# A change to a kernel

A Trainium2 kernel in raw Bass. Each change is traced through the code before it is run; then its result is given, and at the end why.

## The inputs

From the reference program:

~~~python
D_MODEL = 1024
BATCH = 1
SEQ = 128
DEPTH = 4
DEC_BATCH = 1
DEC_SEQ = 512
PAST_LEN = 128
GRID_W = 64
N_MIXERS = 3
N_LAYERS_A = (DEPTH + 2) // 3
N_LAYERS_B = (DEPTH + 1) // 3
N_LAYERS_C = DEPTH // 3
N_MOD = 6
D_FF = 4 * D_MODEL
DEEPNORM_ALPHA = (2.0 * DEPTH) ** 0.25
DEEPNORM_BETA = (8.0 * DEPTH) ** -0.25
LN_EPS = 1e-5
RW_HEAD = 64
RW_HEADS = D_MODEL // RW_HEAD
RW_DECAY_RANK = 64
RW_ICL_RANK = 64
RW_GATE_RANK = 128
RW_GN_EPS = 64e-5
AT_HEAD = 64
AT_HEADS = D_MODEL // AT_HEAD
AT_KV_HEADS = AT_HEADS // 4
Q_BLOCK = 128
ROPE_THETA = 10000.0
DN_HEADS = 8
DN_HEAD_K = D_MODEL // DN_HEADS
DN_HEAD_V = D_MODEL // DN_HEADS
DN_CONV = 3
DN_CHUNK = 64
kernel_name = 'hybrid_dit_rwkv7_gqa_gdn_step'
~~~

The reference program's inputs, by name, type and shape:

~~~text
x_prompt: float32 [1, 128, 1024]
x_sample: float32 [1, 512, 1024]
state_rwkv: float32 [1, 2, 2, 16, 64, 64]
cache_k: float32 [1, 1, 128, 4, 64]
cache_v: float32 [1, 1, 128, 4, 64]
state_delta: float32 [1, 1, 2, 8, 128, 128]
c: float32 [1, 1024]
c_ctx: float32 [1024]
w_mod: float32 [4, 1024, 6144]
b_mod: float32 [4, 6144]
ln_g: float32 [4, 2, 1024]
ln_b: float32 [4, 2, 1024]
w_fc1: float32 [4, 1024, 4096]
w_fc2: float32 [4, 4096, 1024]
rw_mu: float32 [2, 6, 1024]
rw_wrkv: float32 [2, 3, 1024, 1024]
rw_w0: float32 [2, 2, 1024]
rw_w1: float32 [2, 2, 1024, 64]
rw_w2: float32 [2, 2, 64, 1024]
rw_a0: float32 [2, 2, 1024]
rw_a1: float32 [2, 2, 1024, 64]
rw_a2: float32 [2, 2, 64, 1024]
rw_g1: float32 [2, 1024, 128]
rw_g2: float32 [2, 128, 1024]
rw_kk: float32 [2, 1024]
rw_ka: float32 [2, 1024]
rw_rk: float32 [2, 16, 64]
rw_gn_g: float32 [2, 1024]
rw_gn_b: float32 [2, 1024]
rw_wo: float32 [2, 1024, 1024]
at_wqkv: float32 [1, 1024, 1536]
at_qn: float32 [1, 64]
at_kn: float32 [1, 64]
at_wo: float32 [1, 1024, 1024]
dn_win: float32 [1, 1024, 4128]
dn_conv: float32 [1, 3, 3072]
dn_alog: float32 [1, 2, 8]
dn_dtb: float32 [1, 2, 8]
dn_ng: float32 [1, 128]
dn_wo: float32 [1, 1024, 1024]
~~~

## The kernel

This version passes the check below. Parts that the changes do not touch are left out, as marked.

~~~python
from contextlib import ExitStack, contextmanager
import concourse.bass as bass
import numpy as np
from concourse import mybir
F32 = mybir.dt.float32
F32R = mybir.dt.float32r
I32 = mybir.dt.int32
ACT = mybir.ActivationFunctionType
ALU = mybir.AluOpType
AX = mybir.AxisListType
P = 128
D = 1024
DEPTH = 4
NB = D // P
LAT, CTX = 512, 128
T = LAT + CTX
# ... lines 17 to 26 left out
RW_HEADS, DN_HEADS = 16, 8
AT_HEADS, AT_KV, HD = 16, 4, 64
# ... lines 29 to 33 left out
TT = 2 * T
NCHUNK = T // C
# ... lines 36 to 76 left out
def phase(nc, *names):
    made, all_of = {}, []
    assert len(set(names)) == len(names)
    for name in names:
        key, _, n = name.partition(":")
        sems = [nc.alloc_semaphore(unique(f"{key}_{m}")) for m in range(int(n or 1))]
        made[key] = sems if n else sems[0]
        all_of += sems
    yield made
    nc.clear_and_free_semaphores(all_of)
    nc.all_engine_barrier()
@contextmanager
def buffers(nc):
    with ExitStack() as stack:
        count = [0]
        def sb(name, *shape, dt=F32):
            return stack.enter_context(nc.sbuf_tensor(unique(name), [P, *shape], dt))
        def banks(n):
            return [stack.enter_context(nc.psum_tensor(unique(f"bank{b}"), [P, 512], F32)) for b in range(n)]
        yield sb, banks
# ... lines 97 to 101 left out
    return dram[bass.ds(n, 1)].rearrange("a p n -> p (a n)")
def blocks(dram):
# ... lines 104 to 202 stand in the diff
        for c, (hs, xs) in enumerate(((H_LAT, S_LAT), (H_CTX, S_CTX))):
            last = nc.vector.tensor_scalar(g.h[:, b, hs], g.x[:, b, xs], g.mods[:, scale + b, c:c + 1],
# ... lines 205 to 215 stand in the diff
UNITS = 4
def ring_buffers(sb):
    return (sb("ring", 2, NB, 2 * P), *(sb(n, 2, NB, 2 * P, dt=F32R) for n in ("ring_hi", "ring_lo")))
class Splitter:
    def __init__(self, nc, s, sb, w, held=None):
        self.nc, self.s, self.w = nc, s, w
        self.raw, self.hi, self.lo = held or ring_buffers(sb)
    def load(self, sp, i, per, n):
        sp.wait_ge(self.s["wl_ready"], at(i, per, n + 1))
        sp.dma_start(self.raw[:, n % 2].rearrange("p k n -> p (k n)"),
                     slab(self.w, i * per + n)).then_inc(self.s["w_loaded"][n % 2], 16)
# ... lines 227 to 245 left out
    def product(self, acc, n, m, k, x_hi, x_lo, first, end):
# ... lines 247 to 254 left out
def projection(nc, g, w, n_pairs, keep):
    PER = 2
    n_pass = n_pairs // PER
    names = SPLIT_SEMS
    with buffers(nc) as (sb, banks), phase(nc, *names) as s:
        ring = Splitter(nc, s, sb, w)
        x_hi, x_lo = (sb(n, NB, T, dt=F32R) for n in ("src_hi", "src_lo"))
        bank = banks(8)
        acc = [(bank[2 * u], bank[2 * u + 1]) for u in range(UNITS)]
        with nc.Block() as block:
            @block.sync
            def _(sp):
                ring.load_first(sp, FRONT)
                ring.load_first(sp, BACK)
                ring.load(sp, 0, PER, 1)
                with sp.Fori(1, n_pass) as i:
                    for n in range(PER):
                        ring.load(sp, i, PER, n)
# ... lines 273 to 295 left out
            def _(act):
# ... lines 297 to 303 left out
                def block_(i, more):
                    for n in range(PER):
                        if n < PER - 1 or more:
                            ring.upper(act, i, PER, n + 1)
                        for m in range(2):
                            u = 2 * n + m
                            act.wait_ge(s["mm_done"], at(i, UNITS, u + 5))
                            row = keep[:, bass.ds(i * UNITS + u, 1), :].rearrange("p o t -> p (o t)")
# ... lines 312 to 318 left out
            def _(dve):
                def lower(b):
                    dve.wait_ge(s["hi_ready"], b + 1)
                    for ap, cols in token_parts(g.h, b):
                        last = nc.vector.tensor_tensor(x_lo[:, b, cols], ap, x_hi[:, b, cols].bitcast(F32), ALU.subtract)
                    last.then_inc(s["src_ready"], 1)
                dve.sem_inc(s["wl_ready"], 2)
                for b in range(NB):
                    lower(b)
                    if b in (2, 3):
                        ring.rest_first(dve, (FRONT, BACK)[b - 2])
                def block_(i, more):
                    for n in range(PER):
                        if n < PER - 1 or more:
                            ring.rest(dve, i, PER, n + 1)
                with dve.Fori(0, n_pass - 1) as i:
                    block_(i, True)
                block_(n_pass - 1, False)
QUARTER = HALF // 4
# ... lines 338 to 343 stand in the diff
def half_of(h):
    return slice(h * HALF, (h + 1) * HALF)
# ... lines 346 to 355 left out
def slab_done(n):
    if n < OUT_SLABS:
# ... lines 358 to 368 stand in the diff
        raw, w_hi, w_lo = sb("ring", 2, NB, 2 * P), *(sb(n, SLOTS_W, NB, 2 * P, dt=F32R) for n in ("ring_hi", "ring_lo"))
        stage, choice = sb("stage", 4, HALF), sb("choice", 4, P)
        dev, mean_row = sb("deviation", 2, QUARTER), sb("mean_row", 2, QUARTER)
# ... lines 372 to 377 stand in the diff
        into = ((mod_at(layer, 4), mod_at(layer, 3)), nxt)
        col = [V_LN + (layer * 2 + sub) * 2 * NB for sub in (-1, 0, 1)]
# ... lines 380 to 384 left out
        with nc.Block() as block:
            @block.sync
            def _(sp):
# ... lines 388 to 390 left out
                def next_slab(dram, i, n, k):
                    if k is not None:
                        sp.wait_ge(s["wl_ready"], at(i, PER, k))
                    sp.dma_start(raw[:, n % 2].rearrange("p k n -> p (k n)"), slab(dram, i * PER + n)).then_inc(s["w_loaded"][n % 2], 16)
                first_slab(FRONT, s["w_half"])
                if load is not None:
                    sp.dma_start(g.h[:, 0, row_of(0)], load[0][:, half_of(0)]).then_inc(s["src_loaded"][0], 16)
                first_slab(BACK, s["w_loaded"][0])
                if load is not None:
                    for b in range(1, NB):
                        sp.dma_start(g.h[:, b, row_of(0)], load[b][:, half_of(0)]).then_inc(s["src_loaded"][b], 16)
                next_slab(wo, 0, 1, None)
                next_slab(wo, 0, 2, 1)
                if load is not None:
# ... lines 405 to 413 stand in the diff
                            if h == 1 and b >= SHARED:
                                sp.wait_ge(s["gained_too"], b - SHARED + 1)
                            else:
                                sp.wait_ge(s["gained"], NB * h + b + 1)
                            sp.dma_start(g.d["y_out"][b, :, half_of(h)], g.x[:, b, half_of(h)]).then_inc(s["stored"], 16)
                    sp.wait_ge(s["stored"], 32 * NB)
            @block.gpsimd
            def _(pool):
                if layer == 0:
                    nc.gpsimd.memset(past[0][:, 0:NB], ALPHA).then_inc(s["past_cols"], 1)
                    nc.gpsimd.memset(past[0][:, NB:2 * NB], 0.0).then_inc(s["past_cols"], 1)
                else:
                    for part in (slice(0, NB), slice(NB, 2 * NB)):
                        nc.gpsimd.tensor_scalar(past[0][:, part], g.vec[:, col[0] + part.start:col[0] + part.stop], ALPHA, None,
                                                ALU.mult).then_inc(s["past_cols"], 1)
                nc.gpsimd.tensor_scalar(past[1][:, :], g.vec[:, col[1]:col[1] + 2 * NB], ALPHA, None, ALU.mult).then_inc(s["past_cols"], 1)
# ... lines 430 to 435 stand in the diff
                        nc.gpsimd.tensor_tensor(add[sub][:, :, :], scale, wide(g.vec[:, first + NB:first + 2 * NB]), ALU.mult
                                                ).then_inc(s["next_cols"], 1)
                        pool.wait_ge(s["next_cols"], 3 * sub + 2)
                        nc.gpsimd.tensor_tensor(add[sub][:, :, :], add[sub][:, :, :], shift, ALU.add).then_inc(s["next_cols"], 1)
            @block.tensor
            def _(pe):
# ... lines 442 to 450 left out
                def spread_rows(n, rows, done):
                    h = n % 2
                    for j in range(4):
                        last = nc.tensor.matmul(spread[h][:, j * QUARTER:(j + 1) * QUARTER], choice[:, j, :], rows[:, h, :],
# ... lines 455 to 461 stand in the diff
                    h = n % 2
                    for b in range(first, stop):
# ... lines 464 to 685 left out
            def _(dve):
# ... lines 687 to 726 left out
                def scaled(n, b):
                    x = g.x[:, b, half_of(n % 2)]
                    nc.vector.tensor_tensor(x, x, spread[n % 2][:, 0:HALF], ALU.mult).then_inc(s["scaled"], 1)
                def scaled_and_lowered(n):
                    dve.wait_ge(s["rstd_spread"], n + 1)
# ... lines 732 to 736 left out
                def hidden(link, i, wn, n, m, h):
                    row, b = stage[:, wn % 4, :], 2 * n + m
                    dve.wait_ge(s["relu_out"], at(i, UNITS_H, wn + 1))
                    link(nc.vector.tensor_tensor(row, row, row, ALU.mult))
# ... lines 741 to 751 stand in the diff
                    lower(0, b)
                    if load is None and b in (2, 3):
# ... lines 754 to 781 left out
                def quarter(i, first, final):
# ... lines 783 to 791 left out
                    for n in range(2 if first else 0, PER):
                        if n + 2 < PER:
                            rest(i, n + 2)
                        elif not final:
                            rest(i + 1, n + 2 - PER)
# ... lines 797 to 805 stand in the diff
                            join_mlp(i, wn, *order[wn])
                        centred(2)
# ... lines 808 to 810 left out
                        dve.wait_ge(s["rstd_spread"], 3)
# ... lines 812 to 817 left out
                        dve.wait_ge(s["rstd_spread"], 4)
                        for b in range(NB):
                            scaled(3, b)
                        for b in range(SHARED, NB):
                            dve.wait_ge(s["scaled"], 3 * NB + b + 1)
                            for c, _, xs, hs in half_parts(1):
# ... lines 824 to 826 left out
                                else:
# ... lines 828 to 837 stand in the diff
W_COLS = 9
W_END = 3 * P + W_COLS
def low_rank(nc, g, j, low):
    names = ["loaded", "cleared", "neighbours", "shifted", "mixed", "mm_done", "evacuated"]
    with buffers(nc) as (sb, banks), phase(nc, *names) as s:
        wt = sb("low_w", 3, NB, P)
        xi = sb("low_x", 2, NB, HW)
        bank = banks(4)
        inner = slice(1, HW - 1)
        with nc.Block() as block:
            @block.sync
            def _(sp):
                sp.dma_start(wt[:, :, :, :].rearrange("p a k n -> p a (k n)"),
                             g.d["rw_low"][3 * j:3 * j + 3].rearrange("a p n -> p a n")).then_inc(s["loaded"], 16)
# ... lines 852 to 882 left out
            def _(pe):
                pe.wait_ge(s["loaded"], 16)
                for n in range(3):
                    if n >= 2:
                        pe.wait_ge(s["evacuated"], n - 1)
                    for k in range(NB):
                        pe.wait_ge(s["mixed"], NB * n + k + 1)
                        nc.tensor.matmul(bank[2 * (n % 2)][:, :], wt[:, n, k, :], xi[:, n % 2, k, H_LAT],
                                         start=(k == 0), stop=(k == NB - 1))
                        last = nc.tensor.matmul(bank[2 * (n % 2) + 1][:, 0:CTX], wt[:, n, k, :], xi[:, n % 2, k, H_CTX],
                                                start=(k == 0), stop=(k == NB - 1))
                    last.then_inc(s["mm_done"], 1)
            @block.scalar
            def _(act):
                for n, fn in enumerate((ACT.Tanh, ACT.Copy, ACT.Sigmoid)):
                    act.wait_ge(s["mm_done"], n + 1)
# ... lines 899 to 959 stand in the diff
                        pe.wait_ge(s["wl_ready"], n + 3)
                    for m in range(2):
                        u = 2 * n + m
                        pe.wait_ge(s["evacuated"], u + 1)
                        for k in range(NB):
# ... lines 965 to 970 left out
                            last = ring.product(acc[u % DEEP], n, m, k, x_hi, x_lo, k == 0, k == NB - 1)
# ... lines 972 to 991 stand in the diff
                        act.wait_ge(s["block_free"], (NB - 1) * (r - 1) + b + 1)
# ... lines 993 to 997 left out
                def evacuate(u):
                    act.wait_ge(s["mm_done"], u + 5)
                    if u >= DEEP:
                        act.wait_ge(s["stored"][u % DEEP], 16 * (u // DEEP))
                    for h in range(2):
                        last = nc.scalar.copy(stage[:, u % DEEP, h * HALF:(h + 1) * HALF], acc[u % DEEP][h][:, 0:HALF])
# ... lines 1004 to 1011 stand in the diff
                        ring.upper_first(act, FRONT)
# ... lines 1013 to 1022 left out
                for u in range(DEEP):
                    act.wait_ge(s["stored"][u], 16 * (2 * N_SLABS // DEEP))
            @block.vector
            def _(dve):
                def lower(r, b):
                    dve.wait_ge(s["hi_ready"], NB * r + b + 1)
# ... lines 1029 to 1046 stand in the diff
                        dve.wait_ge(s["src_ready"], b - 1)
                    nc.vector.scalar_tensor_tensor(src[:, b % 2, :], g.xx[:, b, :], mu_r[:, b:b + 1], g.h[:, b, :], ALU.mult,
                                                   ALU.add).then_inc(s["mixed"], 1)
# ... lines 1050 to 1055 left out
                for n in range(N_SLABS):
                    if n + 1 < N_SLABS:
                        ring.rest(dve, 0, 0, n + 1)
                    for b in range(NB):
                        if n == 0:
                            dve.wait_ge(s["mixed"], b + 1)
                            nc.vector.scalar_tensor_tensor(g.h[:, b, :], g.xx[:, b, :], mu_k[:, b:b + 1], g.h[:, b, :], ALU.mult,
                                                           ALU.add).then_inc(s["mixed_k"], 1)
                        if n == 1:
# ... lines 1065 to 1081 stand in the diff
SLOTS = PAIRS * NGROUP
ROWS = P // 2
# ... lines 1084 to 1108 left out
def pieces_before():
    count, n = {}, 0
# ... lines 1111 to 1116 left out
    first = s * 2 * C if e else LAT if s == 0 else (s - 1) * 2 * C
# ... lines 1118 to 1121 left out
    turn = pieces_before()
# ... lines 1123 to 1135 left out
        hcols, half, ka2 = sb("hcols", PAIRS, W_COLS), sb("half", PAIRS, 4), sb("ka2", PAIRS, 2)
# ... lines 1137 to 1155 left out
        rows = [slice(0, C), slice(C, P)]
# ... lines 1157 to 1178 left out
                def load(i):
                    sp.dma_start(vv[:, i % 2, 0, :], g.d["rkv"][i + 2 * NB]).then_inc(s["in_loaded"][i % 2], 16)
                    sp.dma_start(hw[:, i % 2, :], g.d["rw_head"][i + j * NB, :, 0:3 * P]).then_inc(s["in_loaded"][i % 2], 16)
                    sp.dma_start(s0[:, i % 2, :], g.d["rw_state"][i + j * NB]).then_inc(s["in_loaded"][i % 2], 16)
# ... lines 1183 to 1759 left out
QTILES = T // P
KTILES = KEYS // P
GROUPS = AT_HEADS // AT_KV
A_GAIN, A_COLS = 0, 2
TILES = GROUPS * QTILES
PAIRS = AT_HEADS // 2
# ... lines 1766 to 2000 left out
                            nc.vector.tensor_tensor(raw[:, n, :], raw[:, n, :], swap[:, n, :], ALU.add).then_inc(s["turned"], 1)
# ... lines 2002 to 2075 left out
C_END = 4 * NCHUNK
N_COLS = 10
def delta_input(nc, g, w, out):
    N_SLABS, DEEP = 16, 2
# ... lines 2080 to 2084 left out
        ring = Splitter(nc, s, sb, w)
# ... lines 2086 to 2089 left out
        rows = sb("rows", R_END)
        nb, ed = sb("neg_beta_decay", TT), sb("to_end", TT)
        tmp = ed[:, :].rearrange("p (a t) -> p a t", a=2)
        cols = sb("cols", DN_HEADS, C_END)
        rate = sb("rate", 2)
        bank = banks(8)
        acc, raw_l, raw_c, turned = [(bank[0], bank[1]), (bank[2], bank[3])], bank[4], bank[5], bank[6:8]
# ... lines 2097 to 2263 left out
                        nc.vector.tensor_scalar(nb[H8, :], rows[H8, R_EG:R_EG + TT], -1.0, None, ALU.mult).then_inc(s["scaled"], 3)
DN_PAIRS = DN_HEADS // 2
# ... lines 2266 to 2268 left out
DQ_YSUM, DQ_YSPREAD = 13, (17, 19, 23, 24)
# ... lines 2270 to 2303 left out
    work, turn = delta_turns()
# ... lines 2305 to 2315 left out
        kr, vr = sb("k_rev", 4, 2, 2 * C), sb("v_rev", 2, 2, 2 * C)
        eg, qd = sb("eg", 3, 2, 4 * C), sb("qd", 3, 2, 4 * C)
        dm, row = sb("dm", 2, NCHUNK, 2, P), sb("row", TT)
        cols, el, taps = sb("cols", DN_PAIRS, 2, C_END), sb("el", DN_PAIRS, 2, 2 * NCHUNK), sb("taps", DN_PAIRS, 2 * N_COLS)
        sq, wide = sb("sq", 2, T), spare_wide
        sums, roots, tmp_n = sb("sums", 2, 10), sb("roots", 2, 10), sb("newton", 2, 2, 10)
# ... lines 2322 to 2332 left out
        rows = [slice(0, C), slice(C, P)]
# ... lines 2334 to 3039 left out
def program(nc, d, layers=DEPTH):
    g = Global()
    g.d = d
    with buffers(nc) as (sb, _):
        g.x, g.const, g.vec = sb("x", NB, T), sb("const", K_END), sb("vec", V_END)
        g.mods = sb("mods", DEPTH * 6 * NB, 2)
        g.ident, g.mean_w = g.mask(K_ID), g.mask(K_MEAN)
# ... lines 3047 to 3056 stand in the diff
                if kind == 0:
# ... lines 3058 to 3075 left out
            nxt = (mod_at(layer + 1, 1), mod_at(layer + 1, 0)) if layer + 1 < layers else None
            sublayer_tail(nc, g, wo, d["w_mlp"][layer * 32:layer * 32 + 32], layer, nxt, None if kind == 1 else d["mixed"])
def weight_slabs(w, per=2 * P):
    k, n = w.shape
    w = w.reshape(k // D, NB, P, n // per, per)
    return np.ascontiguousarray(w.transpose(3, 0, 2, 1, 4)).reshape(-1, P, NB * per)
# ... lines 3082 to 3086 left out
def rwkv_layout(a):
    n_j = a["rw_wrkv"].shape[0]
    slabs = [weight_slabs(a["rw_wrkv"][j, n]) for j in range(n_j) for n in range(3)]
    low, head, state = [], [], []
    for j in range(n_j):
# ... lines 3092 to 3095 left out
        cols = [a["rw_w0"][j, 0], a["rw_w0"][j, 1], a["rw_a0"][j, 0], a["rw_a0"][j, 1], a["rw_kk"][j],
# ... lines 3097 to 3104 left out
def arrays_of(a):
# ... lines 3106 to 3112 left out
    ln = np.stack([a["ln_g"], a["ln_b"]], axis=2)
    d["vectors"] = np.concatenate([columns(ln)] + mu, axis=1)
# ... lines 3115 to 3121 stand in the diff
    d["w_mlp"] = np.concatenate([fc1, fc2], axis=2).reshape(DEPTH * 32, P, -1)
    attention_layout(a, d)
# ... lines 3124 to 3146 left out
def rope_table():
# ... lines 3148 to 3154 left out
    for p in range(P):
        ax, half, f = (p % HD) // (2 * n_freq), (p // n_freq) % 2, p % n_freq
# ... lines 3157 to 3163 stand in the diff
           "dn_state_out": (DN_HEADS // 2, P, 2 * 2 * P)}
def declare(nc, arrays):
# ... lines 3166 to 3189 left out
    return tuple(np.ascontiguousarray(o) for o in out)
~~~

## The check

Each version is built for the chip and then run in the instruction-level simulator with its race detector on. The run must end, and the outputs must be finite and agree with the reference within bounds. A version can fail by a data race, a semaphore race, a deadlock, NaN or inf, wrong values, a read of memory that it has not written, or a refusal by the build. The simulator fills memory that was never written with NaN and refuses most reads of bytes that still belong to an earlier tile. The race detector takes semaphore waits and drains, with what follows from them, as order. Queue order serves between TensorE's matmuls and transposes, except in the row-tile case below; on another engine it does not order a compute instruction's write after an earlier compute instruction's read, whatever the distance. It also counts as data races, when nothing orders them, two engines on one PSUM bank and 32-partition quadrant, reads included; two matmuls from different row tiles of one tiling mode into one bank and quadrant; and two Pool instructions in which different Q7 cores both read or both write the same 16 partitions, the cores being counted from each operand's start partition. A wait on an engine's compute instruction covers its earlier compute instructions. Most reads of SBUF or PSUM bytes last written under another tensor's name are refused, padding included.

## Change 1, to the kernel above

~~~diff
--- before.py
+++ after.py
@@ -104,99 +104,17 @@
     return dram.rearrange("b p t -> p b t")
 def mod_at(layer, piece):
     return (layer * 6 + piece) * NB
-def start(nc, g):
-    with phase(nc, "loaded", "sig") as s, nc.Block() as block:
-        @block.sync
-        def _(sp):
-            sp.dma_start(g.x[:, :, :], blocks(g.d["x_t"])).then_inc(s["loaded"], 16)
-            sp.dma_start(g.const[:, :], g.d["consts"]).then_inc(s["loaded"], 16)
-            sp.dma_start(g.vec[:, :], g.d["vectors"]).then_inc(s["loaded"], 16)
-            sp.dma_start(g.bmod[:, :], g.d["b_mod_t"]).then_inc(s["loaded"], 16)
-            sp.dma_start(g.cond[:, :, :], g.d["cond_t"]).then_inc(s["loaded"], 16)
-        @block.scalar
-        def _(act):
-            act.wait_ge(s["loaded"], 80)
-            nc.scalar.activation(g.silu[:, :, :], g.cond[:, :, :], ACT.Sigmoid).then_inc(s["sig"], 1)
-        @block.vector
-        def _(dve):
-            dve.wait_ge(s["sig"], 1)
-            nc.vector.tensor_tensor(g.silu[:, :, :], g.silu[:, :, :], g.cond[:, :, :], ALU.mult)
 NS = 512
-MOD_STEPS = 6 * D // NS
-MOD_BLOCKS = NS // P
-MOD_RING = 3
-MOD_LATE = 24
-MOD_AHEAD = DEPTH * MOD_STEPS - MOD_LATE
 def scales_plus_one(nc, g, pieces):
     for layer, piece in pieces:
         part = g.mods[:, mod_at(layer, piece):mod_at(layer, piece) + NB, :]
         nc.vector.tensor_scalar_add(part, part, 1.0)
 def selection_table():
-    t = np.zeros((P, 2), np.float32)
-    for cond in range(2):
-        t[:, cond] = np.arange(P) % 32 == cond
+    t = np.zeros((P, 2 * 4), np.float32)
+    for j in range(4):
+        for cond in range(2):
+            t[32 * j + cond, 2 * j + cond] = 1.0
     return t
-def modulation(nc, g, n_slabs):
-    slabs = list(range(n_slabs))
-    with buffers(nc) as (sb, banks), phase(
-            nc, f"w_loaded:{MOD_RING}", "sel_loaded", "padded", "sums_ready", "rows_ready", "cols_ready", "cols_added") as s:
-        ring, rows = sb("mod_ring", MOD_RING, NB, NS), sb("mod_rows", 2, NS)
-        silu32, sel = sb("silu32", NB, 32), sb("sel", 2)
-        bank = banks(4)
-        with nc.Block() as block:
-            @block.sync
-            def _(sp):
-                sp.dma_start(sel[:, :], g.d["mod_sel"]).then_inc(s["sel_loaded"], 16)
-                for n, slab_n in enumerate(slabs):
-                    if n >= MOD_RING:
-                        sp.wait_ge(s["sums_ready"], n - MOD_RING + 1)
-                    sp.dma_start(ring[:, n % MOD_RING].rearrange("p k n -> p (k n)"),
-                                 g.d["w_mod"][slab_n]).then_inc(s["w_loaded"][n % MOD_RING], 16)
-            @block.tensor
-            def _(pe):
-                def columns_of(n):
-                    pe.wait_ge(s["rows_ready"], n + 1)
-                    if n >= 2:
-                        pe.wait_ge(s["cols_added"], n - 1)
-                    for m in range(MOD_BLOCKS):
-                        last = nc.tensor.matmul(bank[2 + n % 2][:, 2 * m:2 * m + 2], rows[:, n % 2, m * P:(m + 1) * P], sel[:, :],
-                                                start=True, stop=True)
-                    last.then_inc(s["cols_ready"], 1)
-                pe.wait_ge(s["padded"], 2)
-                pe.wait_ge(s["sel_loaded"], 16)
-                for n in range(len(slabs)):
-                    pe.wait_ge(s["w_loaded"][n % MOD_RING], 16 * (n // MOD_RING + 1))
-                    if n >= 2:
-                        pe.wait_ge(s["rows_ready"], n - 1)
-                    for k in range(NB):
-                        kr = slice(32 * (k % 4), 32 * (k % 4) + 32)
-                        last = nc.tensor.matmul(bank[n % 2][kr, :], silu32[:, k, :], ring[:, n % MOD_RING, k, :], start=(k < 4),
-                                                stop=(k >= 4))
-                    last.then_inc(s["sums_ready"], 1)
-                    if n >= 1:
-                        columns_of(n - 1)
-                columns_of(len(slabs) - 1)
-            @block.scalar
-            def _(act):
-                for n in range(len(slabs)):
-                    act.wait_ge(s["sums_ready"], n + 1)
-                    if n >= 2:
-                        act.wait_ge(s["cols_ready"], n - 1)
-                    nc.scalar.copy(rows[:, n % 2, :], bank[n % 2][:, :]).then_inc(s["rows_ready"], 1)
-            @block.vector
-            def _(dve):
-                nc.vector.memset(silu32[:, :, :], 0.0).then_inc(s["padded"], 1)
-                dve.wait_ge(s["padded"], 1)
-                nc.vector.tensor_copy(silu32[:, :, 0:2], g.silu[:, :, :]).then_inc(s["padded"], 1)
-                for n, slab_n in enumerate(slabs):
-                    dve.wait_ge(s["cols_ready"], n + 1)
-                    here = slice(slab_n * MOD_BLOCKS, (slab_n + 1) * MOD_BLOCKS)
-                    for c in range(2):
-                        last = nc.vector.tensor_tensor(g.mods[:, here, c:c + 1].rearrange("p n o -> p (n o)"),
-                                                       bank[2 + n % 2][:, c:2 * MOD_BLOCKS:2], g.bmod[:, here], ALU.add)
-                    last.then_inc(s["cols_added"], 1)
-                dve.wait_ge(s["cols_added"], len(slabs))
-                scales_plus_one(nc, g, [(layer, piece) for layer in range(DEPTH // 2) for piece in (1, 4)])
 def modulate_blocks(dve, nc, g, ready, scale, shift, done=None):
     for b in range(NB):
         ready(b)
@@ -205,11 +123,77 @@
                                            g.mods[:, shift + b, c:c + 1], ALU.mult, ALU.add)
         if done is not None:
             last.then_inc(done, 1)
-def first_modulate(nc, g):
-    with phase(nc, "unused"), nc.Block() as block:
-        @block.vector
-        def _(dve):
-            modulate_blocks(dve, nc, g, lambda b: None, mod_at(0, 1), mod_at(0, 0))
+def opening(nc, g):
+    FIRST = 2 * NB
+    COLS = FIRST * P
+    with buffers(nc) as (sb, banks), phase(
+            nc, f"w_loaded:{NB}", "cond_loaded", "row_loaded", "sel_loaded", "bias_loaded", f"x_loaded:{NB}", "rest_loaded", "sig",
+            "row_sig", "row_ready", "row_stored", "silu", "padded", "sums_ready", "rows_ready", "cols_ready", "added", "plus_one") as s:
+        w, rows = sb("mod_slabs", NB, COLS), sb("mod_rows", NS)
+        cond, silu, row, row_silu = sb("cond", NB, 2), sb("silu", NB, 2), sb("cond_row", 2 * D), sb("silu_row", 2 * D)
+        silu32, sel = sb("silu32", NB, 32), sb("sel", 2 * 4)
+        sums, cols = banks(2)
+        with nc.Block() as block:
+            @block.sync
+            def _(sp):
+                sp.dma_start(cond[:, :, :], g.d["cond_t"]).then_inc(s["cond_loaded"], 16)
+                for k in range(NB):
+                    sp.dma_start(w[:, k, :], g.d["w_mod_first"][k]).then_inc(s["w_loaded"][k], 16)
+                    if k == 0:
+                        sp.dma_start(sel[:, :], g.d["mod_sel"]).then_inc(s["sel_loaded"], 16)
+                        sp.dma_start(row[0:1, :], g.d["cond_row"]).then_inc(s["row_loaded"], 16)
+                        sp.dma_start(g.bmod[:, :], g.d["b_mod_t"]).then_inc(s["bias_loaded"], 16)
+                for b in range(NB):
+                    sp.dma_start(g.x[:, b, :], g.d["x_t"][b]).then_inc(s["x_loaded"][b], 16)
+                sp.dma_start(g.vec[:, :], g.d["vectors"]).then_inc(s["rest_loaded"], 16)
+                sp.dma_start(g.const[:, :], g.d["consts"]).then_inc(s["rest_loaded"], 16)
+                sp.wait_ge(s["row_ready"], 1)
+                sp.dma_start(g.d["silu_row"], row_silu[0:1, :]).then_inc(s["row_stored"], 16)
+                sp.wait_ge(s["row_stored"], 16)
+                sp.wait_ge(s["rest_loaded"], 32)
+            @block.tensor
+            def _(pe):
+                pe.wait_ge(s["padded"], 2)
+                for k in range(NB):
+                    pe.wait_ge(s["w_loaded"][k], 16)
+                    for j in range(4):
+                        last = nc.tensor.matmul(sums[32 * j:32 * j + 32, :], silu32[:, k, :], w[:, k, j * NS:(j + 1) * NS],
+                                                start=(k == 0), stop=(k == NB - 1))
+                last.then_inc(s["sums_ready"], 1)
+                pe.wait_ge(s["sel_loaded"], 16)
+                pe.wait_ge(s["rows_ready"], 1)
+                for m in range(4):
+                    last = nc.tensor.matmul(cols[:, 8 * m:8 * m + 8], rows[:, m * P:(m + 1) * P], sel[:, :], start=True, stop=True)
+                last.then_inc(s["cols_ready"], 1)
+            @block.scalar
+            def _(act):
+                act.wait_ge(s["cond_loaded"], 16)
+                nc.scalar.activation(silu[:, :, :], cond[:, :, :], ACT.Sigmoid).then_inc(s["sig"], 1)
+                act.wait_ge(s["row_loaded"], 16)
+                nc.scalar.activation(row_silu[0:1, :], row[0:1, :], ACT.Sigmoid).then_inc(s["row_sig"], 1)
+                act.wait_ge(s["sums_ready"], 1)
+                nc.scalar.copy(rows[:, :], sums[:, :]).then_inc(s["rows_ready"], 1)
+            @block.vector
+            def _(dve):
+                nc.vector.memset(silu32[:, :, :], 0.0).then_inc(s["padded"], 1)
+                dve.wait_ge(s["sig"], 1)
+                dve.wait_ge(s["padded"], 1)
+                nc.vector.tensor_tensor(silu32[:, :, 0:2], silu[:, :, :], cond[:, :, :], ALU.mult).then_inc(s["padded"], 1)
+                dve.wait_ge(s["row_sig"], 1)
+                nc.vector.tensor_tensor(row_silu[0:1, :], row_silu[0:1, :], row[0:1, :], ALU.mult).then_inc(s["row_ready"], 1)
+                dve.wait_ge(s["bias_loaded"], 16)
+                dve.wait_ge(s["cols_ready"], 1)
+                for j in range(4):
+                    here = slice(4 * j, 4 * j + 4)
+                    for c in range(2):
+                        last = nc.vector.tensor_tensor(g.mods[:, here, c:c + 1].rearrange("p n o -> p (n o)"),
+                                                       cols[:, 2 * j + c:4 * 8:8], g.bmod[:, here], ALU.add)
+                last.then_inc(s["added"], 1)
+                dve.wait_ge(s["added"], 1)
+                part = g.mods[:, NB:FIRST, :]
+                nc.vector.tensor_scalar_add(part, part, 1.0).then_inc(s["plus_one"], 1)
+                dve.wait_ge(s["plus_one"], 1)
+                modulate_blocks(dve, nc, g, lambda b: dve.wait_ge(s["x_loaded"][b], 16), mod_at(0, 1), mod_at(0, 0))
 SPLIT_SEMS = ["w_loaded:2", "wh_ready", "wl_ready", "mm_done", "evacuated", "hi_ready", "src_ready", "w_half", "wh_half", "wl_half"]
 FRONT, BACK = slice(0, NB // 2), slice(NB // 2, NB)
 HALF = T // 2
@@ -338,6 +322,8 @@
 OUT_SLABS, QUARTERS, PER, SLOTS_W = 4, NFB // NB, 8, 4
 LAST = QUARTERS - 1
 SHARED = 5
+MOD_TILES = 2 * 6 * NB
+MOD_K = D // 2
 UNITS_H = 2 * NB
 def row_of(h):
     return slice(1 + h + h * HALF, 1 + h + (h + 1) * HALF)
@@ -358,11 +344,17 @@
         return UNITS_H // 2 + 2 * (n + 1)
     n -= OUT_SLABS
     return UNITS_H + {0: 6, 1: 8}.get(n, 4 * (n + 1))
+def mod_tiles(i, n):
+    by_slab = {(0, 0): 0, (0, 1): 0, (3, 0): 3, (3, 1): 3}
+    count = lambda i, n: by_slab.get((i, n), 0 if i == 3 else 3 if n < 4 else 5)
+    first = sum(count(a, b) for a in range(QUARTERS) for b in range(PER) if (a, b) < (i, n))
+    return range(first, first + count(i, n))
 def sublayer_tail(nc, g, wo, w, layer, nxt, load):
     names = ["warm", "w_half", "w_loaded:2", "wh_half", "wh_ready", "wl_half", "wl_ready", f"src_loaded:{NB}", "src_rest",
              "hi_ready", "src_ready", "past_cols", "next_cols", "prescaled", "mm_done", "joined", "relu_out", "link", "hidden",
              "chosen", "mean_sums", "mean_rows", "mean_spread", "centred", "squares", "var_sums", "deviation", "root",
-             "rstd_spread", "scaled", "modulated", "gained", "gained_too", "stored"]
+             "rstd_spread", "scaled", "modulated", "gained", "gained_too", "stored",
+             "rows_loaded", "tile_loaded:2", "tile_used", "mod_added"]
     with buffers(nc) as (sb, banks), phase(nc, *names) as s:
         x_hi, x_lo = (sb(n, NB, T, dt=F32R) for n in ("src_hi", "src_lo"))
         y_hi, y_lo = sb("hidden_hi", NB, T, dt=F32R), over(nc, g.h_at, "hidden_lo", NB, HW, dt=F32R)
@@ -372,6 +364,8 @@
         past = [sb("past", 2 * NB) for _ in range(2)]
         mul, add = ([sb(n, NB, 2) for _ in range(2)] for n in ("next_scale", "next_shift"))
         warm = sb("warm", 1)
+        if nxt is not None:
+            tile, silu, partial = sb("mod_tile", 2, MOD_K), sb("silu_rows", 2, MOD_K), sb("mod_partial", 6 * NB, 2)
         bank = banks(8)
         acc, sums, spread = bank[0:4], bank[4:6], bank[6:8]
         gate = (mod_at(layer, 2), mod_at(layer, 5))
@@ -405,9 +399,30 @@
                     for b in range(NB):
                         sp.dma_start(g.h[:, b, row_of(1)], load[b][:, half_of(1)]).then_inc(s["src_rest"], 16)
                 next_slab(wo, 0, 3, 2)
-                with sp.Fori(0, QUARTERS) as i:
+                def load_rows(half):
+                    for c in range(2):
+                        first = c * D + half * MOD_K
+                        sp.dma_start(silu[:, c, :], g.d["silu_row"][:, first:first + MOD_K].to_broadcast([P, MOD_K])
+                                     ).then_inc(s["rows_loaded"], 16)
+                def load_tiles(i, n):
+                    for t in mod_tiles(i, n):
+                        if t == MOD_TILES // 2:
+                            sp.wait_ge(s["tile_used"], t)
+                            load_rows(1)
+                        if t >= 2:
+                            sp.wait_ge(s["tile_used"], t - 1)
+                        sp.dma_start(tile[:, t % 2, :], g.d["w_mod_next"][layer * MOD_TILES + t]).then_inc(s["tile_loaded"][t % 2], 16)
+                for n in range(OUT_SLABS):
+                    next_slab(w, 0, n, n + OUT_SLABS - 1)
+                if nxt is not None:
+                    load_rows(0)
+                for i in range(QUARTERS):
                     for n in range(PER):
-                        next_slab(w, i, n, n + OUT_SLABS - 1)
+                        ahead, place = divmod(n + OUT_SLABS, PER)
+                        if i + ahead < QUARTERS:
+                            next_slab(w, i + ahead, place, place + OUT_SLABS - 1)
+                        if nxt is not None:
+                            load_tiles(i, n)
                 if nxt is None:
                     for h in range(2):
                         for b in range(NB):
@@ -430,6 +445,8 @@
                 wide = lambda ap: ap.unsqueeze(2).to_broadcast([P, NB, 2])
                 for sub, pieces in enumerate(into):
                     if pieces is not None:
+                        if sub == 1:
+                            pool.wait_ge(s["mod_added"], 3)
                         scale, shift = (g.mods[:, at_:at_ + NB, :] for at_ in pieces)
                         first = col[1 + sub]
                         nc.gpsimd.tensor_tensor(mul[sub][:, :, :], scale, wide(g.vec[:, first:first + NB]), ALU.mult).then_inc(s["next_cols"], 1)
@@ -455,7 +472,7 @@
                                                 start=True, stop=True)
                     last.then_inc(done, 1)
                 def spread_mean(n):
-                    pe.wait_ge(s["chosen"], 2)
+                    pe.wait_ge(s["chosen"], 2 + 2 * (n // 2))
                     pe.wait_ge(s["mean_rows"], n + 1)
                     spread_rows(n, mean_row, s["mean_spread"])
                 def var_pieces(n, first, stop):
@@ -741,11 +758,42 @@
                     link(nc.vector.tensor_copy(y_hi[:, b, half_of(h)], row))
                     nc.vector.tensor_tensor(y_lo[:, b, row_of(h)], row, y_hi[:, b, half_of(h)].bitcast(F32),
                                             ALU.subtract).then_inc(s["hidden"], 1)
-                nc.vector.memset(choice[:, :, :], 0.0).then_inc(s["chosen"], 1)
-                dve.wait_ge(s["chosen"], 1)
-                for j in range(4):
-                    last = nc.vector.memset(choice[32 * j:32 * j + 1, j, :], 1.0)
-                last.then_inc(s["chosen"], 1)
+                def choose(n):
+                    nc.vector.memset(choice[:, :, :], 0.0).then_inc(s["chosen"], 1)
+                    dve.wait_ge(s["chosen"], 2 * n + 1)
+                    for j in range(4):
+                        last = nc.vector.memset(choice[32 * j:32 * j + 1, j, :], 1.0)
+                    last.then_inc(s["chosen"], 1)
+                def columns_of(i, n, part):
+                    product = choice[:, :, :].rearrange("p j m -> p (j m)")
+                    tiles = mod_tiles(i, n) if nxt is not None else ()
+                    for t in tiles[len(tiles) * part // 4:len(tiles) * (part + 1) // 4]:
+                        half, f = divmod(t, MOD_TILES // 2)
+                        dve.wait_ge(s["tile_loaded"][t % 2], 16 * (t // 2 + 1))
+                        if t % (MOD_TILES // 2) == 0:
+                            dve.wait_ge(s["rows_loaded"], 32 * (half + 1))
+                        if t:
+                            dve.wait_ge(s["tile_used"], t)
+                        for c in range(2):
+                            into_ = partial[:, f, c:c + 1] if half else g.mods[:, 6 * NB * (layer + 1) + f, c:c + 1]
+                            last = nc.vector.scalar_tensor_tensor(tile[:, t % 2, :] if c else product, tile[:, t % 2, :], 1.0, silu[:, c, :], ALU.mult, ALU.mult,
+                                                                  accum_out=into_)
+                        last.then_inc(s["tile_used"], 1)
+                def columns_done():
+                    here = slice(6 * NB * (layer + 1), 6 * NB * (layer + 2))
+                    dve.wait_ge(s["tile_used"], MOD_TILES)
+                    nc.vector.tensor_tensor(g.mods[:, here, :], g.mods[:, here, :], partial[:, :, :], ALU.add).then_inc(s["mod_added"], 1)
+                    dve.wait_ge(s["mod_added"], 1)
+                    for c in range(2):
+                        part = g.mods[:, here, c:c + 1].rearrange("p n o -> p (n o)")
+                        last = nc.vector.tensor_tensor(part, part, g.bmod[:, here], ALU.add)
+                    last.then_inc(s["mod_added"], 1)
+                    dve.wait_ge(s["mod_added"], 2)
+                    for piece in (1, 4):
+                        part = g.mods[:, mod_at(layer + 1, piece):mod_at(layer + 1, piece) + NB, :]
+                        last = nc.vector.tensor_scalar_add(part, part, 1.0)
+                    last.then_inc(s["mod_added"], 1)
+                choose(0)
                 for b in range(NB):
                     if load is not None and b < 2:
                         rest_first((FRONT, BACK)[b])
@@ -797,9 +845,15 @@
                         if n < 4:
                             for wn in range(4 * n, 4 * n + 4):
                                 hidden(link, i, wn, *order[wn])
+                                columns_of(i, n, wn % 4)
                         elif not final:
                             for wn in range(4 * n, 4 * n + 4):
                                 join_mlp(i, wn, *order[wn])
+                                columns_of(i, n, wn % 4)
+                        if final and n == 1:
+                            if nxt is not None:
+                                columns_done()
+                            choose(1)
                     link.end()
                     if final:
                         for wn in range(16, 24):
@@ -828,10 +882,8 @@
                                     last = nc.vector.tensor_scalar(g.x[:, b, xs], g.x[:, b, xs], g.vec[:, col[2] + b:col[2] + b + 1],
                                                                    g.vec[:, col[2] + NB + b:col[2] + NB + b + 1], ALU.mult, ALU.add)
                             last.then_inc(s["gained_too"], 1)
-                quarter(0, True, False)
-                with dve.Fori(1, LAST) as i:
-                    quarter(i, False, False)
-                quarter(LAST, False, True)
+                for i in range(QUARTERS):
+                    quarter(i, i == 0, i == LAST)
 def chunked(ap):
     return ap.rearrange("p (u c) -> p u c", c=C)
 W_W0, W_A0, W_KK, W_KA, W_RK, W_GG, W_GB = 0, 2, 4, 5, 6, 7, 8
@@ -899,61 +951,46 @@
                     nc.scalar.activation(low[:, n, S_LAT], bank[2 * (n % 2)][:, :], fn)
                     nc.scalar.activation(low[:, n, S_CTX], bank[2 * (n % 2) + 1][:, 0:CTX], fn).then_inc(s["evacuated"], 1)
 def three_projections(nc, g, w, out, mix, late_mods):
-    SOURCES, SLABS, DEEP, MODS = 3, 4, 2, 1
+    SOURCES, SLABS, DEEP = 3, 4, 2
+    FIRST_COL, TILES = 2 * NB, 4 * NB
+    BY_SLAB = (1, 1, 3, 2, 4, 4, 4, 2, 4, 4, 3, 0)
     N_SLABS, PER_SOURCE = SOURCES * SLABS, 2 * SLABS
-    names = SPLIT_SEMS + ["stored:2", "mixed", "mixed_k", "mixed_v", "turn", "block_free", "mod_loaded:1", "sel_loaded", "padded",
-                          "mod_sums", "mod_rows", "mod_cols", "mod_added"]
+    names = SPLIT_SEMS + ["stored:2", "mixed", "mixed_k", "mixed_v", "turn", "block_free", "row_loaded", "tile_loaded:2",
+                          "tile_used", "mod_added"]
     with buffers(nc) as (sb, banks), phase(nc, *names) as s:
         ring = Splitter(nc, s, sb, w)
         x_hi, x_lo = (sb(n, NB, T, dt=F32R) for n in ("src_hi", "src_lo"))
         stage, src, turn = sb("stage", DEEP, T), sb("src", 2, HW), sb("mu_turn", NB)
-        bank = banks(8)
+        bank = banks(2 * DEEP)
         acc = [(bank[2 * u], bank[2 * u + 1]) for u in range(DEEP)]
-        sum_bank, col_bank = bank[4], bank[5]
         if late_mods:
-            mod_w, mod_row, silu32, sel = sb("mod_ring", MODS, NB, NS), sb("mod_rows", NS), sb("silu32", NB, 32), sb("sel", 2)
+            tile, silu, product = sb("mod_tile", 2, D), sb("silu_rows", 2, D), sb("mod_product", D)
         mu_r, mu_k, mu_v = (g.vec[:, col:col + NB] for col in mix)
         def source(r, b):
             return token_parts(*((src, b % 2), (g.h, b), (g.xx, b))[r])
         with nc.Block() as block:
             @block.sync
             def _(sp):
-                def load_mod(j):
-                    if j >= MODS:
-                        sp.wait_ge(s["mod_sums"], j - MODS + 1)
-                    sp.dma_start(mod_w[:, j % MODS].rearrange("p k n -> p (k n)"), g.d["w_mod"][MOD_AHEAD + j]
-                                 ).then_inc(s["mod_loaded"][j % MODS], 16)
+                def load_tiles(n):
+                    for t in range(sum(BY_SLAB[:n]), sum(BY_SLAB[:n + 1])):
+                        if t >= 2:
+                            sp.wait_ge(s["tile_used"], t - 1)
+                        sp.dma_start(tile[:, t % 2, :], g.d["w_mod_0"][t]).then_inc(s["tile_loaded"][t % 2], 16)
                 ring.load_first(sp, FRONT)
                 ring.load_first(sp, BACK)
                 if late_mods:
-                    sp.dma_start(sel[:, :], g.d["mod_sel"]).then_inc(s["sel_loaded"], 16)
-                for n in range(1, N_SLABS):
-                    ring.load(sp, 0, 0, n)
-                    if late_mods and n >= 2:
-                        for j in (2 * n - 4, 2 * n - 3):
-                            load_mod(j)
-                if late_mods:
-                    for j in range(MOD_LATE - 4, MOD_LATE):
-                        load_mod(j)
+                    for c in range(2):
+                        sp.dma_start(silu[:, c, :], g.d["silu_row"][:, c * D:(c + 1) * D].to_broadcast([P, D])).then_inc(s["row_loaded"], 16)
+                ring.load(sp, 0, 0, 1)
+                ring.load(sp, 0, 0, 2)
+                for n in range(N_SLABS):
+                    if n + 3 < N_SLABS:
+                        ring.load(sp, 0, 0, n + 3)
+                    if late_mods:
+                        load_tiles(n)
             @block.tensor
             def _(pe):
-                def mod_sums(j):
-                    pe.wait_ge(s["mod_loaded"][j % MODS], 16 * (j // MODS + 1))
-                    for k in range(NB):
-                        kr = slice(32 * (k % 4), 32 * (k % 4) + 32)
-                        last = nc.tensor.matmul(sum_bank[kr, :], silu32[:, k, :], mod_w[:, j % MODS, k, :], start=(k < 4), stop=(k >= 4))
-                    last.then_inc(s["mod_sums"], 1)
-                def mod_columns(j):
-                    pe.wait_ge(s["mod_rows"], j + 1)
-                    if j >= 1:
-                        pe.wait_ge(s["mod_added"], j)
-                    for m in range(MOD_BLOCKS):
-                        last = nc.tensor.matmul(col_bank[:, 2 * m:2 * m + 2], mod_row[:, m * P:(m + 1) * P], sel[:, :], start=True, stop=True)
-                    last.then_inc(s["mod_cols"], 1)
                 pe.sem_inc(s["mm_done"], 4)
-                if late_mods:
-                    pe.wait_ge(s["padded"], 2)
-                    pe.wait_ge(s["sel_loaded"], 16)
                 for n in range(N_SLABS):
                     r = n // SLABS
                     if n:
@@ -972,20 +1009,9 @@
                             if u % PER_SOURCE == PER_SOURCE - 1 and k < NB - 1:
                                 last.then_inc(s["block_free"], 1)
                         last.then_inc(s["mm_done"], 1)
-                        if late_mods:
-                            if u >= 1:
-                                mod_columns(u - 1)
-                            mod_sums(u)
-                if late_mods:
-                    mod_columns(MOD_LATE - 1)
             @block.scalar
             def _(act):
                 act.sem_inc(s["evacuated"], DEEP)
-                def mod_row_out(j):
-                    act.wait_ge(s["mod_sums"], j + 1)
-                    if j >= 1:
-                        act.wait_ge(s["mod_cols"], j)
-                    nc.scalar.copy(mod_row[:, :], sum_bank[:, :]).then_inc(s["mod_rows"], 1)
                 def upper_source(r, b):
                     act.wait_ge(s[("mixed", "mixed_k", "mixed_v")[r]], b + 1)
                     if r and b < NB - 1:
@@ -1004,8 +1030,6 @@
                     last.then_inc(s["evacuated"], 1)
                     act.wait_ge(s["evacuated"], u + 1 + DEEP)
                     act.dma_start(out[u], stage[:, u % DEEP, :]).then_inc(s["stored"][u % DEEP], 16)
-                    if late_mods:
-                        mod_row_out(u)
                 for b in range(NB):
                     upper_source(0, b)
                     if b == 2:
@@ -1029,18 +1053,27 @@
                     for ap, cols in source(r, b):
                         last = nc.vector.tensor_tensor(x_lo[:, b, cols], ap, x_hi[:, b, cols].bitcast(F32), ALU.subtract)
                     last.then_inc(s["src_ready"], 1)
-                def mods_out(j):
-                    dve.wait_ge(s["mod_cols"], j + 1)
-                    here = slice((MOD_AHEAD + j) * MOD_BLOCKS, (MOD_AHEAD + j + 1) * MOD_BLOCKS)
+                def column(t):
+                    dve.wait_ge(s["tile_loaded"][t % 2], 16 * (t // 2 + 1))
+                    if t == 0:
+                        dve.wait_ge(s["row_loaded"], 32)
+                    n = FIRST_COL + t
+                    if t:
+                        dve.wait_ge(s["tile_used"], t)
                     for c in range(2):
-                        last = nc.vector.tensor_tensor(g.mods[:, here, c:c + 1].rearrange("p n o -> p (n o)"),
-                                                       col_bank[:, c:2 * MOD_BLOCKS:2], g.bmod[:, here], ALU.add)
+                        last = nc.vector.scalar_tensor_tensor(tile[:, t % 2, :] if c else product[:, :], tile[:, t % 2, :], 1.0, silu[:, c, :], ALU.mult, ALU.mult,
+                                                              accum_out=g.mods[:, n, c:c + 1])
+                    last.then_inc(s["tile_used"], 1)
+                def columns_done():
+                    here = slice(FIRST_COL, FIRST_COL + TILES)
+                    dve.wait_ge(s["tile_used"], TILES)
+                    for c in range(2):
+                        part = g.mods[:, here, c:c + 1].rearrange("p n o -> p (n o)")
+                        last = nc.vector.tensor_tensor(part, part, g.bmod[:, here], ALU.add)
                     last.then_inc(s["mod_added"], 1)
+                    dve.wait_ge(s["mod_added"], 1)
+                    scales_plus_one(nc, g, [(0, 4)])
                 dve.sem_inc(s["wl_ready"], 2)
-                if late_mods:
-                    nc.vector.memset(silu32[:, :, :], 0.0).then_inc(s["padded"], 1)
-                    dve.wait_ge(s["padded"], 1)
-                    nc.vector.tensor_copy(silu32[:, :, 0:2], g.silu[:, :, :]).then_inc(s["padded"], 1)
                 nc.vector.tensor_tensor(turn[:, :], mu_v, mu_k, ALU.subtract).then_inc(s["turn"], 1)
                 for b in range(NB):
                     if b >= 2:
@@ -1065,17 +1098,14 @@
                             dve.wait_ge(s["mixed_k"], b + 1)
                             nc.vector.scalar_tensor_tensor(g.xx[:, b, :], g.xx[:, b, :], turn[:, b:b + 1], g.h[:, b, :], ALU.mult,
                                                            ALU.add).then_inc(s["mixed_v"], 1)
-                    if late_mods and n >= 1:
-                        mods_out(2 * n - 1)
+                    if late_mods:
+                        for t in range(sum(BY_SLAB[:n]), sum(BY_SLAB[:n + 1])):
+                            column(t)
                     if n % SLABS == SLABS - 1 and n + 1 < N_SLABS:
                         for b in range(NB):
                             lower(n // SLABS + 1, b)
-                    if late_mods:
-                        mods_out(2 * n)
                 if late_mods:
-                    mods_out(MOD_LATE - 1)
-                    dve.wait_ge(s["mod_added"], MOD_LATE)
-                    scales_plus_one(nc, g, [(n, piece) for n in range(DEPTH // 2, DEPTH) for piece in (1, 4)])
+                    columns_done()
 STEPS = NCHUNK
 ORDER = (8, 9, 0, 1, 2, 3, 4, 5, 6, 7)
 PAIRS = NB
@@ -3047,10 +3077,8 @@
         g.eps_ln, g.eps_gn, g.eps_nrm = (g.const[:, K_EPS + n:K_EPS + n + 1] for n in range(3))
         g.h = sb("h", NB, HW)
         g.h_at = end_of(nc, NB * HW * 4)
-        g.bmod, g.cond, g.silu = sb("bmod", DEPTH * 6 * NB), sb("cond", NB, 2), sb("silu", NB, 2)
-        start(nc, g)
-        modulation(nc, g, MOD_AHEAD)
-        first_modulate(nc, g)
+        g.bmod = sb("bmod", DEPTH * 6 * NB)
+        opening(nc, g)
         for layer in range(layers):
             kind, j = layer % 3, layer // 3
             with buffers(nc) as (sb2, _):
@@ -3115,7 +3143,11 @@
     d["b_mod_t"] = columns(a["b_mod"])
     cond = np.stack([a["c"][0], a["c_ctx"]], axis=0)
     d["cond_t"] = cond.reshape(2, NB, P).transpose(2, 1, 0)
-    d["w_mod"] = np.concatenate([weight_slabs(w, 512) for w in a["w_mod"]])
+    d["cond_row"] = cond.reshape(1, 2 * D)
+    d["w_mod_first"] = a["w_mod"][0][:, :2 * D].reshape(NB, P, 2 * D)
+    turned = a["w_mod"].transpose(0, 2, 1).reshape(DEPTH, 6 * NB, P, 2, MOD_K)
+    d["w_mod_0"] = turned[0, 2 * NB:].reshape(4 * NB, P, D)
+    d["w_mod_next"] = turned[1:].transpose(0, 3, 1, 2, 4).reshape(-1, P, MOD_K)
     d["rw_wrkv"], d["rw_low"], d["rw_head"], d["rw_state"], d["rw_wo"] = rwkv_layout(a)
     fc1 = np.stack([weight_slabs(w) for w in a["w_fc1"]]).reshape(DEPTH, 4, 4, P, -1)
     fc2 = np.stack([weight_slabs(w) for w in a["w_fc2"]]).reshape(DEPTH, 4, 4, P, -1).transpose(0, 2, 1, 3, 4)
@@ -3157,7 +3189,7 @@
         tab[p, 0, :LAT] = np.cos(ang[:, ax, f])
         tab[p, 1, :LAT] = np.sin(ang[:, ax, f]) * (1.0 if half else -1.0)
     return tab
-SCRATCH = {"rkv": (3 * NB, P, T), "mixed": (NB, P, T), "key_scale": (AT_KV, T),
+SCRATCH = {"silu_row": (1, 2 * D), "rkv": (3 * NB, P, T), "mixed": (NB, P, T), "key_scale": (AT_KV, T),
            "dn_proj": (32, P, T), "dn_gates": (2, 2, DN_HEADS, T),
            "dn_rows": (DN_HEADS, R_END), "dn_cols": (DN_HEADS, P, C_END)}
 OUTPUTS = {"y_out": (NB, P, T), "rw_state_out": (RW_LAYERS * NB, P, 2 * C), "kv_out": (4, P, CTX),
~~~

### Trace

1. Hunks in order.
 - `start`, `modulation` and `first_modulate` go; `selection_table` becomes [128, 8].
 - `opening` is new: `w` of 8 × 2048 floats, `rows`, `silu32`, banks `sums` and `cols`, and about 18 semaphores.
 - Constants `MOD_TILES` = 96 and `MOD_K` = 512; `mod_tiles`; new semaphores `rows_loaded`, `tile_loaded:2`, `tile_used`, `mod_added`.
 - `sublayer_tail` gains `tile`, `silu`, `partial`. SP and DVE loops are unrolled in Python. Pool waits for `mod_added`, and `spread_mean` waits for a later `chosen`. `choose` and `columns_of` reuse `choice`, and `columns_done` is added.
 - `three_projections` drops the modulation matmuls and banks 4 to 7. It gains `tile`, `silu`, `product`, `column(t)` and `columns_done`.
 - `program` and the host layout get `cond_row`, `w_mod_first`, `w_mod_0`, `w_mod_next` and scratch `silu_row`.

2. `opening`, PE. Is `silu32` whole before the matmuls? `padded` reaches 1 at the memset and 2 at the product into columns 0:2, and `pe.wait_ge(s["padded"], 2)` comes first. Slab k is waited for through `w_loaded[k]`, one semaphore per slab. For each k the four outputs go to partitions 32j to 32j+31 of one bank. The Trainium skill's PSUM page gives the `first_mm` clear as bank × quadrants written, so four groups open in four quadrants do not clear each other. All are column tiles with K = 128, so no row tiles differ.

3. `opening`, columns. `sums` row 32j+c holds output columns 512j onward for condition c, and the remaining rows are zeros from padded `silu32`. `sel[32j+c, 2j+c] = 1`, so `cols[:, 8m+2j+c]` is block 4j+m. DVE reads `cols[:, 2j+c:32:8]`, four values, into `here` = 4j to 4j+3. That matches. The scalar copy waits for `sums_ready`, and the second PE batch waits for `rows_ready`, so `sums` is settled. `bias_loaded` covers `bmod`; `added` and `plus_one` separate the in-place add and the modulate; `x_loaded[b]` covers each block of x.

4. `opening`, the row. `row_silu` is written by ACT, multiplied in place after `row_sig`, and stored after `row_ready`. SP waits for `row_stored` 16 before the phase barrier, so later loads of `silu_row` see written bytes. `rest_loaded` 32 covers `vec` and `const`.

5. `mod_tiles` count. Quarter 0: 0, 0, 3, 3, 5, 5, 5, 5 = 26. Quarters 1 and 2: 12 + 20 = 32 each. Quarter 3: 3 + 3 = 6. The total is 96 = `MOD_TILES`, so `columns_done` can be met. `BY_SLAB` sums to 32 = `TILES`, and 16 + 32 = 48 columns per layer.

6. Can SP and DVE block each other in the tail? SP issues weight slabs four ahead and then the tiles of slab n. A tile t ≥ 2 waits for `tile_used` t−1. DVE at slab n first makes the `rest` of slab n+2, which a slab four ahead needs, then uses tiles of slab n in order. At t = 48 SP waits for `tile_used` 48 and reloads `silu`; DVE waits for `rows_loaded` 64. No cycle appears. Pool's `mod_added` 3 is met by the three increments of `columns_done` in the last quarter at n = 1, before the final normalisation.

7. `choice` as scratch. Its 4 × 128 floats equal `MOD_K`. PE reads it for spreads 0 and 1; `scaled_and_lowered` waits for `rstd_spread` n+1, and the hidden units follow from the lowered halves, though part of that order is left out. `choose(1)` raises `chosen` from 2 to 3 and 4, after `columns_done` has waited for `tile_used` 96, and `spread_mean(2)` waits for 4. `product` of tile t is written after `wait_ge(s["tile_used"], t)`, so successive writes of it are ordered.

8. `column(t)` in layer 0, the first such code met. For t = 0: waits `tile_loaded[0]` 16 and `row_loaded` 32, no `tile_used` wait. Then come
 `scalar_tensor_tensor(tile[:, t % 2, :] if c else product[:, :], tile[:, t % 2, :], 1.0, silu[:, c, :], ...)`
 for c = 0 and c = 1. With c = 0 the instruction reads `tile[:, 0, :]` (4 KiB per partition) and writes `product`. With c = 1 it reads the same 4 KiB and writes its result over them. Is there a wait between the two? The only increment is `last.then_inc(s["tile_used"], 1)` after the loop, and both `wait_ge` calls stand before the loop. So the c = 1 write follows the c = 0 read on VectorE by queue order alone. The check's detector does not take that as order for a write after an earlier read.

9. Does anything else close it? The accumulator outputs go to different columns of `g.mods` and carry no wait. No drain is written between them. The kernel elsewhere treats this pair as needing a wait: before `src[:, b % 2]` is rewritten by DVE, `dve.wait_ge(s["src_ready"], b - 1)` waits for DVE's own `lower`, which read that slot; `dve.wait_ge(s["mixed"], b + 1)` likewise precedes the overwrite of `g.h`. The case stays open at t = 0, at t = 16 (slot 0) and at t = 31 (slot 1).

10. `columns_of` in the tail has the same form: c = 0 writes `product` over `choice` and reads `tile[:, t % 2, :]`, then c = 1 overwrites that tile with no wait. The values would likely come out right, and nothing reads the tile afterwards, so this is likely not a value fault. The DMA refill waits for `tile_used`, which covers both instructions.

11. Remaining: `three_projections` removes about 19 KiB (ring 16, row 2, `silu32` 1) and adds 20 KiB; `g.cond` and `g.silu` also go, so growth is small. `w_mod_0` rows are [P, D] with K along the free axis, matching the broadcast `silu` rows. `w_mod_next` index layer × 96 + half × 48 + f matches the host transpose. Operands are SBUF fp32 on VectorE.

12. Weighing: the opening, counts and layout hold. The unguarded overwrite in `column(t)`, met in layer 0 and repeated in every tail with a next layer, rests on no schedule choice: nothing orders the pair. The forecast is that the race detector reports the write of `tile` by c = 1 against the read by c = 0.

Verdict before the run: it fails with a data race (chance of passing: 14 in 100).

### Result

The version passed the check. It also gave the right result on a Trainium2 chip.

## Why change 1 passed

A near version failed with a data race:

~~~text
RaceCondition: Single-core race (core 0)
WRITE(mod_product_101) without proper synchronization with prior op WRITE(mod_product_101) which is DVE instruction #110, but this WRITE is only synchronized with DVE instructions through #101.
[cut]
~~~

From that version to this one:

~~~diff
--- before.py
+++ after.py
@@ -773,7 +773,9 @@
                         if t % (MOD_TILES // 2) == 0:
                             dve.wait_ge(s["rows_loaded"], 32 * (half + 1))
+                        if t:
+                            dve.wait_ge(s["tile_used"], t)
                         for c in range(2):
                             into_ = partial[:, f, c:c + 1] if half else g.mods[:, 6 * NB * (layer + 1) + f, c:c + 1]
-                            last = nc.vector.scalar_tensor_tensor(product, tile[:, t % 2, :], 1.0, silu[:, c, :], ALU.mult, ALU.mult,
+                            last = nc.vector.scalar_tensor_tensor(tile[:, t % 2, :] if c else product, tile[:, t % 2, :], 1.0, silu[:, c, :], ALU.mult, ALU.mult,
                                                                   accum_out=into_)
                         last.then_inc(s["tile_used"], 1)
@@ -1057,6 +1059,8 @@
                         dve.wait_ge(s["row_loaded"], 32)
                     n = FIRST_COL + t
+                    if t:
+                        dve.wait_ge(s["tile_used"], t)
                     for c in range(2):
-                        last = nc.vector.scalar_tensor_tensor(product[:, :], tile[:, t % 2, :], 1.0, silu[:, c, :], ALU.mult, ALU.mult,
+                        last = nc.vector.scalar_tensor_tensor(tile[:, t % 2, :] if c else product[:, :], tile[:, t % 2, :], 1.0, silu[:, c, :], ALU.mult, ALU.mult,
                                                               accum_out=g.mods[:, n, c:c + 1])
                     last.then_inc(s["tile_used"], 1)
~~~

The riskiest place is the scratch output of the two multiply-and-accumulate instructions in `column(t)`. Their products are discarded, but each is a VectorE write. In the near version both c = 0 and c = 1 wrote `product[:, :]`, and no `tile_used` wait stood before the next tile's pair. The message reports WRITE(`mod_product_101`) against a prior WRITE by DVE #110, synchronized only through #101. It does not name the pair, but the printed code writes `mod_product` only in `column(t)`, so it is two of these instructions: c = 0 then c = 1 of one tile, or c = 1 then the next tile's c = 0.

The passing lines remove both. `tile[:, t % 2, :] if c else product[:, :]` gives the pair different outputs, and `dve.wait_ge(s["tile_used"], t)` puts the next write of `product` after tile t−1's pair. The earlier write of the tile slot is the DMA, covered by `tile_loaded`; its refill waits for `tile_used` t−1. The rule, from the message, is that VectorE queue order does not cover write after write.

In the tail, `product` over `choice` has the same form; its race was not run.

One point stays open: c = 1 overwrites the tile that c = 0 read, with no wait between. The check's stated rule would refuse that, yet the version passed. Nothing printed says why; c = 1 also reads those bytes itself.

The trace in hindsight. Steps 8, 9 and 12 went wrong: "So the c = 1 write follows the c = 0 read on VectorE by queue order alone." The missing wait is really missing; the false part was taking the detector's report as certain. Step 8 noted that c = 1 reads the same slot it overwrites but gave that no weight, and it never considered that `accum_out` may, by the Trainium skill's VectorE page, make c = 0 a main instruction followed by an accumulator read. That was visible in the call and should have lowered the confidence, though it does not prove the order.

Step 9 inferred a requirement from `dve.wait_ge(s["mixed"], b + 1)`; a wait written elsewhere shows only a habit. Step 10 noted correctly that the values survive, and the chip result agrees. Step 7 gave the right line for successive writes of `product`, but did not see that the alternating output is what keeps c = 0 and c = 1 apart. The counts of 96, 32 and 20 KiB hold. Step 1's "about 18 semaphores" is false: `opening` lists 18 names, and `w_loaded` and `x_loaded` have eight semaphores each, so it allocates 32.

To carry over. When paired VectorE instructions discard their main output and keep `accum_out`, check each scratch write against the previous write of the same bytes, within the pair and across trips. Treat an in-place overwrite of a tile the preceding instruction read as an open question about the detector, not a certain race.
